# A change to a kernel

A Trainium2 kernel in Tile for eight cores. Each change is traced through the code before it is run; then its result is given, and at the end why.

## The inputs

From the reference program:

~~~python
D_MODEL = 1024
BATCH = 1
SEQ = 1024
DEPTH = 1
GRID_W = 64
D_MIX = 2 * D_MODEL
SSM_HEADS = 16
SSM_HEAD_DIM = 64
D_SSM = SSM_HEADS * SSM_HEAD_DIM
SSM_GROUPS = 2
HEADS_PER_GROUP = SSM_HEADS // SSM_GROUPS
D_STATE = 128
D_CONV = 5
CHUNK = 128
CONV_DIM = D_SSM + 2 * SSM_GROUPS * D_STATE
NA_HEADS = 16
NA_HEAD_DIM = 64
D_NA = NA_HEADS * NA_HEAD_DIM
NA_MAX_ROWS = 8
NA_COLS = 16
D_FF = 4 * D_MODEL
PROJ_DIM = D_SSM + CONV_DIM + 2 * SSM_HEADS + 3 * D_NA
EPS = 1e-5
kernel_name = "hymba_ssd_natten_sqrelu_block"
_drawn_inputs = setup_float32
def setup_float32(seed: int = 0) -> dict:
    key = jax.random.key(0)
    ks = jax.random.split(key, 20)
    f32 = jnp.float32
    L = DEPTH
    nrm = lambda k, shape, s: jax.random.normal(k, shape, f32) * s
    dt0 = jnp.exp(jax.random.uniform(ks[4], (L, 2, SSM_HEADS), f32, np.log(1e-3), np.log(1e-1)))
    dt_bias = dt0 + jnp.log(-jnp.expm1(-dt0))
    a_log = jnp.log(jax.random.uniform(ks[5], (L, 2, SSM_HEADS), f32, 1.0, 16.0))
    return {
        "x": jax.random.normal(ks[0], (BATCH, SEQ, D_MODEL), f32),
        "norm_mix_w": 1.0 + nrm(ks[1], (L, D_MODEL), 0.02),
        "w_in": nrm(ks[2], (L, D_MODEL, PROJ_DIM), D_MODEL ** -0.5),
        "conv_w": nrm(ks[3], (L, D_CONV, CONV_DIM), D_CONV ** -0.5),
        "conv_b": nrm(ks[6], (L, CONV_DIM), 0.02),
        "dt_bias_fwd": dt_bias[:, 0],
        "dt_bias_bwd": dt_bias[:, 1],
        "a_log_fwd": a_log[:, 0],
        "a_log_bwd": a_log[:, 1],
        "d_skip": 1.0 + nrm(ks[7], (L, SSM_HEADS), 0.02),
        "ssm_norm_w": 1.0 + nrm(ks[8], (L, D_SSM), 0.02),
        "q_norm_w": 1.0 + nrm(ks[9], (L, NA_HEAD_DIM), 0.02),
        "k_norm_w": 1.0 + nrm(ks[10], (L, NA_HEAD_DIM), 0.02),
        "rel_pos_bias": nrm(ks[11], (L, NA_HEADS, 2 * NA_MAX_ROWS - 1, 2 * NA_COLS - 1), 0.1),
        "w_out": nrm(ks[12], (L, D_MIX, D_MODEL), D_MIX ** -0.5),
        "norm_mlp_w": 1.0 + nrm(ks[13], (L, D_MODEL), 0.02),
        "w_mlp_in": nrm(ks[14], (L, D_MODEL, D_FF), D_MODEL ** -0.5),
        "w_mlp_out": nrm(ks[15], (L, D_FF, D_MODEL), D_FF ** -0.5),
    }
def setup_float32(seed=0):
    import zlib
    import numpy as np
    out = dict(_drawn_inputs(seed))
    spreads = {}
    factors = {'norm_mix_w': 2.885,
     'conv_b': 2.881,
     'd_skip': 8.0,
     'ssm_norm_w': 5.012,
     'q_norm_w': 8.0,
     'k_norm_w': 8.0,
     'rel_pos_bias': 6.867,
     'norm_mlp_w': 3.349}
    for name, (base, spread) in spreads.items():
        noise = np.random.default_rng([zlib.crc32(name.encode()), seed]).standard_normal(out[name].shape)
        drawn = base * np.exp(spread * noise) if base else spread * noise
        out[name] = __import__('jax').numpy.asarray(drawn.astype(out[name].dtype))
    for name, factor in factors.items():
        out[name] = (out[name] * factor).astype(out[name].dtype)
    return out
def setup_inputs():
    return {k: jnp.asarray(v).astype(jnp.bfloat16) for k, v in setup_float32(0).items()}
~~~

## The kernel

This version passes the check below. Parts that the changes do not touch are left out, as marked.

~~~python
from concourse import mybir, bass
F32, BF, H16 = mybir.dt.float32, mybir.dt.bfloat16, mybir.dt.float16
AF = mybir.ActivationFunctionType
OP = mybir.AluOpType
AX = mybir.AxisListType
EPS = 1e-5
CORES = ("core_a", "core_b", "hbm")
def input_shard_spec():
    return {
        "rel_pos_bias": (None, CORES, None, None),
        "dt_bias_fwd": (None, CORES),
        "dt_bias_bwd": (None, CORES),
# ... lines 13 to 16 left out
def kernel(tc, ins, outs):
    nc = tc.nc
    G = [list(range(8))]
# ... lines 20 to 22 left out
    with es:
        es.enter_context(nc.allow_non_contiguous_dma(reason="column slices of weights"))
        P0 = es.enter_context(tc.tile_pool(name="p0", bufs=1, side="left"))
        DR = es.enter_context(tc.tile_pool(name="dram", bufs=1, space=bass.MemoryType.DRAM))
        PS = es.enter_context(tc.psum_pool(name="ps", bufs=1))
        def pst(shape, dtype=F32, tag="g", bufs=3):
            return PS.tile(shape, dtype, tag=tag, bufs=bufs, name=tag)
        es1 = contextlib.ExitStack()
        P1 = es1.enter_context(tc.tile_pool(name="p1", bufs=1, side="left"))
# ... lines 32 to 34 left out
        PN = esn.enter_context(tc.tile_pool(name="pn", bufs=1, side="right"))
        es2 = contextlib.ExitStack()
        P2 = es2.enter_context(tc.tile_pool(name="p2", bufs=1, side="right"))
# ... lines 38 to 52 left out
        def load_w(s, base):
            n = 132 if s == "v" else 128
            w = P1.tile([128, 8, n], BF, name="w_" + s)
            dq.dma_start(out=w[:, :, 0:128],
                         in_=w_in_d[0, :, bass.ds(pid * 128 + base, 128)].rearrange("(k p) n -> p k n", p=128))
            wseg[s] = w
        load_w("xs", 1024)
# ... lines 60 to 71 left out
        dtb = P0.tile([128, 4], BF, name="dtb")
        alog = P0.tile([128, 4], BF, name="alog")
        dsk = P0.tile([128, 1], BF, name="dsk")
        for d, nm in enumerate(("fwd", "bwd")):
            dq.dma_start(out=dtb[:, 2 * d:2 * d + 2], in_=ins["dt_bias_" + nm][0, :].partition_broadcast(128))
            dq.dma_start(out=alog[:, 2 * d:2 * d + 2], in_=ins["a_log_" + nm][0, :].partition_broadcast(128))
# ... lines 78 to 81 left out
        for i, nm in enumerate(("q_norm_w", "k_norm_w")):
            dq.dma_start(out=rowsB[30 + i:31 + i, :].rearrange("o (r d) -> o r d", d=64),
                         in_=ins[nm][0:1, :].unsqueeze(1).to_broadcast([1, 2, 64]))
        load_w("k", 3616)
        load_w("q", 2592)
        wv = wseg["v"]
# ... lines 88 to 93 left out
        bcr = P2.tile([128, 8, 2, 128], BF, name="bcr")
        esb = contextlib.ExitStack()
        cb_ = esb.enter_context(tc.collective(replica_groups=G, shared_outs=[bcr[:]], sems=1))
        (sb_,) = cb_.sems
        def const(cmp, cm, pat, name):
            t = P0.tile([128, 128], BF, name=name)
            nc.gpsimd.memset(t[:], 1.0)
            nc.gpsimd.affine_select(out=t[:], in_=t[:], pattern=[[pat, 128]], compare_op=cmp, fill=0.0,
                                    base=0, channel_multiplier=cm)
            return t
        identb = const(OP.is_equal, 1, -1, "identb")
        nc.scalar.preload_act_table_set("silu_and_others")
# ... lines 106 to 112 left out
        hT = P1.tile([128, 8, 1028], H16, name="hT")
        nc.gpsimd.memset(hT[:, :, 0:2], 0.0)
        nc.gpsimd.memset(hT[:, :, 1026:1028], 0.0)
        gpid = nc.gpsimd.partition_id()
        nc.gpsimd.dma_start(out=zr[:, 64:994], in_=ins["rel_pos_bias"][0].rearrange("h a b -> (h a b)").unsqueeze(0))
        Tr = P1.tile([64, 15, 48], BF, name="Tr")
        nc.vector.memset(Tr[:], 0.0)
        sel = P1.tile([64, 4, 128], BF, name="sel")
        nc.vector.memset(sel[:], 0.0)
        sela = P1.tile([64, 128], BF, name="sela")
        nc.vector.memset(sela[:], 0.0)
        mcol = P1.tile([64, 3, 32], BF, name="mcol")
        nc.vector.memset(mcol[:], 0.0)
        mrow = P1.tile([64, 4, 11], BF, name="mrow")
        nc.vector.memset(mrow[:], 0.0)
        for ii in range(4):
            if ii:
                nc.vector.memset(mrow[:, ii, 0:ii], -1e30)
            if ii < 3:
                nc.vector.memset(mrow[:, ii, ii + 8:11], -1e30)
        tri_le = const(OP.is_ge, -1, 1, "tri_le")
        tri_ge = const(OP.is_ge, 1, -1, "tri_ge")
        ones = P0.tile([128, 128], BF, name="ones")
        nc.vector.memset(ones[:], 1.0)
# ... lines 137 to 142 left out
        one_t = P0.tile([128, 1], F32, name="one_t")
        nc.vector.memset(one_t[:], 1.0)
        u = P2.tile([128, 1028], BF, name="u")
# ... lines 146 to 150 left out
        def sumsq(t, eng):
            if eng == "a":
                junk = P1.tile([128, 1024], BF, tag="junka", bufs=1, name="junka")
                nc.scalar.activation(out=junk[:], in_=xt[t][:], func=AF.Square, accum_out=ss[:, t:t + 1])
            else:
                junk = P1.tile([128, 1024], BF, tag="junkv", bufs=1, name="junkv")
                nc.vector.tensor_tensor_reduce(out=junk[:], in0=xt[t][:], in1=xt[t][:], scale=1.0, scalar=0.0,
                                               op0=OP.mult, op1=OP.add, accum_out=ss[:, t:t + 1])
            nc.gpsimd.tensor_scalar(rs[:, t:t + 1], ss[:, t:t + 1], 1.0 / 1024, EPS, op0=OP.mult, op1=OP.add)
            nc.gpsimd.tensor_tensor(out=rs[:, t:t + 1], in0=rs[:, t:t + 1], in1=nhalf[:], op=OP.pow)
        def scale_h(t):
            nc.vector.tensor_scalar(hs[t][:], xt[t][:], rs[:, t:t + 1], None, op0=OP.mult)
        def transp(t, tps):
            tt = t % 4
            for k in range(8):
                nc.tensor.transpose(tps[k // 2][:, k % 2, tt * 128:tt * 128 + 128], hs[t][:, k * 128:k * 128 + 128], identh[:])
        def evac(half, tps):
            for k in (0, 4, 1, 5, 2, 6, 3, 7):
                dst = hT[:, k, 2 + half * 512:2 + half * 512 + 512]
                if k < 4:
                    nc.vector.tensor_scalar(dst, tps[k // 2][:, k % 2, :], pcA[:, k:k + 1], None, op0=OP.mult)
                else:
                    nc.scalar.activation(out=dst, in_=tps[k // 2][:, k % 2, :], func=AF.Copy, scale=pcA[:, k:k + 1])
        def proj(seg, half, tag="g", bufs=3):
            ps = pst([128, 512], tag=tag, bufs=bufs)
            for k in range(8):
                nc.tensor.matmul(ps[:], lhsT=wseg[seg][:, k, :], rhs=hT[:, k, 2 + half * 512:2 + half * 512 + 512],
                                 start=(k == 0), stop=(k == 7))
            return ps
        def tpbanks():
            return [pst([128, 2, 512], H16) for _ in range(3)] + [pst([128, 2, 512], H16, tag="pv", bufs=1)]
        tps = tpbanks()
# ... lines 183 to 185 left out
        transp(0, tps)
        sumsq(2, "a")
        scale_h(1)
        transp(1, tps)
        sumsq(3, "v")
        pA = pst([128, 8], BF, tag="pt", bufs=1)
        nc.tensor.transpose(pA[:], rowsA[0:8, :], identb[0:8, 0:8])
        pcA = P0.tile([128, 24], F32, name="pcA")
        scale_h(2)
        nc.vector.tensor_copy(pcA[:, 0:8], pA[:])
        transp(2, tps)
        scale_h(3)
        transp(3, tps)
        sumsq(4, "a")
# ... lines 200 to 219 stand in the diff
            nc.tensor.transpose(pB[:, 0:32], rowsB[:], identb[0:32, 0:32])
            nc.tensor.transpose(pB[:, 32:48], rowsC[:], identb[0:16, 0:16])
            nc.vector.tensor_copy(pcB[:], pB[:, 0:32])
            nc.vector.tensor_copy(pcA[:, 8:24], pB[:, 32:48])
        diags = P2.tile([128, 25, 128], BF, name="diags")
        def mkdiag(js, eng="v"):
            for j in js:
                if eng == "v":
                    nc.vector.tensor_scalar(diags[:, j, :], identb[:], pcB[:, 5 + j:6 + j], None, op0=OP.mult)
                else:
                    nc.scalar.activation(out=diags[:, j, :], in_=identb[:], func=AF.Copy, scale=pcB[:, 5 + j:6 + j])
        V = PN.tile([128, 4, 4, 128], BF, name="V")
        COL0 = (0, 8, 24, 32)
        dtr = P2.tile([128, 4, 8], F32, name="dtr")
        VT = []
        def vproj(half):
            ps = pst([128, 512], tag="s", bufs=3)
            for k in range(8):
                nc.tensor.matmul(ps[:], lhsT=wv[:, k, 0:128], rhs=hT[:, k, 2 + half * 512:2 + half * 512 + 512],
                                 start=(k == 0), stop=(k == 7))
            src = ps[:].rearrange("p (r c) -> p r c", c=64)
            for b in range(4):
                o = VT[b // 2][:, b % 2, 2 * half:2 * half + 2, :].rearrange("p a (r c) -> p (a r) c", c=32)
# ... lines 243 to 247 left out
        def vtok(b2):
            tp = pst([128, 8, 128], BF, tag="s", bufs=3)
            for i in range(8):
                nc.tensor.transpose(tp[:, i, :], VT[b2][:, i // 4, i % 4, :], identb[:])
            nc.vector.tensor_copy(V[:, 2 * b2:2 * b2 + 2, :, :].rearrange("p a b c -> p (a b) c"), tp[:])
        tps = tpbanks()
        scale_h(4)
        xsp0 = proj("xs", 0, "s", 3)
        sz = P2.tile([128, 1024], BF, name="sz")
        transp(4, tps)
        sumsq(6, "a")
        scale_h(5)
        transp(5, tps)
        sumsq(7, "v")
        sa = scr[:]
        for h in range(2):
            src = bass.AP(sa.tensor, sa.offset + 64 + h * 465 - 16, [[1, 16], [31, 15], [1, 48]])
            nc.gpsimd.dma_start(out=Tr[h * 32:h * 32 + 16, :, :], in_=src)
        scale_h(6)
        nc.vector.tensor_copy(u[:, 2:514], xsp0[:])
        transp(6, tps)
        scale_h(7)
        zp0 = proj("z", 0, "s", 3)
        transp(7, tps)
        nc.scalar.activation(out=sz[:, 0:512], in_=zp0[:], func=AF.Silu)
        evac(1, tps)
        VT += [P1.tile([128, 2, 4, 128], BF, tag="h", bufs=4, name="VT") for _ in range(2)]
        vproj(0)
        param_cols()
# ... lines 277 to 285 stand in the diff
        nc.vector.tensor_copy(u[:, 514:1026], xsp1[:])
        mkdiag(range(15, 25))
        for b2 in range(2):
            ps = pst([128, 2, 132])
            for b in range(2):
                s = 2 * b2 + b
                for k in range(8):
# ... lines 293 to 319 stand in the diff
        for s in range(4):
            for j in range(5):
                nc.tensor.matmul(cp[:, s, :], lhsT=diags[:, 5 + 4 * j + s, :], rhs=ubc[:, s, j:j + 128],
                                 start=(j == 0), stop=(j == 4))
        for s in range(4):
            isC, g = s // 2, s % 2
            nc.scalar.activation(out=bcs[:, 4 * g:4 * g + 4, isC, :], in_=cp[:, s, :].unsqueeze(1).to_broadcast([128, 4, 128]),
                                 func=AF.Silu, bias=pcB[:, 1 + s:2 + s])
        xsT = P2.tile([128, 1024], BF, name="xsT")
        for half in range(2):
            cp = pst([128, 512], tag="s", bufs=3)
            for j in range(5):
# ... lines 332 to 358 stand in the diff
        nc.vector.tensor_scalar(dskd[:], identb[:], dskf[:], None, op0=OP.mult)
        qw8 = P0.tile([128, 1], F32, name="qw8")
        nc.vector.tensor_scalar(qw8[:], pcB[:, 30:31], pcB[:, 31:32], 0.125, op0=OP.mult, op1=OP.mult)
        kT = PN.tile([128, 1024], H16, name="kT")
        def qk_norm(s, half, ps):
            sq = PN.tile([128, 512], BF, tag="sq", bufs=2, name="sq")
            nc.scalar.activation(out=sq[:], in_=ps[:], func=AF.Square)
            return sq
        def qk_fin(s, half, ps, sq):
            sps = pst([128, 512], tag="s", bufs=3)
            nc.tensor.matmul(sps[:], lhsT=bd[:], rhs=sq[:], start=True, stop=True)
            ln = PN.tile([128, 512], F32, tag="sb", bufs=2, name="ln")
            nc.scalar.activation(out=sps[:], in_=sps[:], func=AF.Ln, scale=1.0 / 64, bias=eps_t[:])
            nc.scalar.activation(out=ln[:], in_=sps[:], func=AF.Exp, scale=-0.5)
            if s == "k":
                nc.vector.scalar_tensor_tensor(out=kT[:, half * 512:half * 512 + 512], in0=ps[:], scalar=qw8[:],
                                               in1=ln[:], op0=OP.mult, op1=OP.mult)
            else:
                for h in range(2):
                    r = slice(h * 64, h * 64 + 64)
                    for ah in range(2):
                        cs = slice(256 * ah, 256 * ah + 256)
                        nc.vector.tensor_tensor(
# ... lines 382 to 402 stand in the diff
            for c in range(8):
                src = xsT[:, c * 128:c * 128 + 128] if s == "xs" else bcr[:, c, 0, :]
                nc.tensor.transpose(tp[:, c, :], src, identb[:])
# ... lines 406 to 438 stand in the diff
        def state_unit(d, g4):
            order = list(range(8)) if d == 0 else list(range(7, -1, -1))
            ps = pst([128, 4, 128])
            for n4 in range(4):
                if g4 * 4 + n4 < 7:
                    c = order[g4 * 4 + n4]
                    nc.tensor.matmul(ps[:, n4, :], lhsT=tok["B"][:, c, :], rhs=xdec[:, c, d, :], start=True, stop=True)
            for n4 in range(4):
                idx = g4 * 4 + n4
                if idx == 7:
                    continue
                c, cn = order[idx], order[idx + 1]
                for h in range(2):
                    hh = slice(h * 64, h * 64 + 64)
                    nc.vector.scalar_tensor_tensor(out=Hs[:, cn, d, hh], in0=Hs[:, c, d, hh],
                                                   scalar=cd[:, 2 * d + h, c:c + 1], in1=ps[:, n4, hh],
                                                   op0=OP.mult, op1=OP.add)
# ... lines 456 to 462 stand in the diff
            nc.tensor.matmul(yp[:], lhsT=dskd[:], rhs=xsT[:, hf * 512:hf * 512 + 512], start=True, stop=False,
                             skip_group_check=True)
            for h in range(2):
# ... lines 466 to 474 stand in the diff
                                    in1=sz[:, hf * 512:hf * 512 + 512].rearrange("p (a b) -> p a b", b=128), op=OP.mult)
        s_na = P0.tile([128, 8, 128], BF, name="s_na")
        s_naf = s_na[:].rearrange("p a b -> p (a b)")
        st = {}
        R0, NR, ER = (0, 0, 4, 8), (8, 11, 11, 8), (4, 0, 0, 0)
        prs = [PN.tile([128, 384], H16, name="pr%d" % i) for i in range(3)]
        for p_ in prs:
            nc.gpsimd.memset(p_[:, 352:384], 0.0)
        def na_scores(i):
            a, b = divmod(i, 4)
            n = NR[a] * 32
            bt = (0, 1, 1, 2)[b]
            S = pst([128, 384], tag="s", bufs=3)
# ... lines 488 to 490 left out
            tab = TB[:, bt, :, :] if a in (1, 2) else TU[:, bt, ER[a]:ER[a] + 8, :]
            nm = PN.tile([128, 1], F32, tag="nm", bufs=4, name="nm")
            nc.vector.tensor_tensor_reduce(out=S[:, 0:n], in0=S[:, 0:n], in1=tab.rearrange("p a b -> p (a b)"), scale=-1.0,
                                           scalar=3e38, op0=OP.add, op1=OP.min, accum_out=nm[:])
            st[i] = [S, nm]
        def na_exp(i):
# ... lines 497 to 499 left out
            sm = PN.tile([128, 1], F32, tag="sm", bufs=4, name="sm")
            nc.scalar.activation(out=pr[:, 0:n], in_=sb[:, 0:n], func=AF.Exp, scale=-1.0, bias=nm[:], accum_out=sm[:])
            st[i] = [pr, sm]
        def na_diag(i):
            pr, sm = st[i]
            ri = PN.tile([128, 1], F32, tag="ri", bufs=4, name="ri")
            nc.vector.reciprocal(ri[:], sm[:])
            dg = PN.tile([128, 128], H16, tag="dg", bufs=3, name="dg")
            nc.vector.tensor_scalar(dg[:], identh[:], ri[:], None, op0=OP.mult)
            st[i] = [pr, dg]
        def na_pt(i):
            pr, dg = st[i]
            nk = (2, 3, 3, 2)[i // 4]
            pt = pst([128, 3, 128], tag="pt", bufs=1)
            for kk in range(nk):
                nc.tensor.matmul(pt[:, kk, :], lhsT=pr[:, kk * 128:kk * 128 + 128], rhs=dg[:], start=True, stop=True)
            pts = PN.tile([128, 3, 128], H16, tag="pts", bufs=2, name="pts")
            nc.scalar.copy(pts[:, 0:nk, :], pt[:, 0:nk, :])
            st[i] = pts
        def na_pv(i):
            a, b = divmod(i, 4)
            if b == 0:
                st["pv"] = pst([128, 4, 128], tag="pv", bufs=1)
            pv, pts = st["pv"], st[i]
            nk = (2, 3, 3, 2)[a]
            for kk in range(nk):
                nc.tensor.matmul(pv[:, b, :], lhsT=V[:, b, R0[a] // 4 + kk, :], rhs=pts[:, kk, :],
                                 start=(kk == 0), stop=(kk == nk - 1))
            if b == 3:
                for h in range(2):
                    r = slice(h * 64, h * 64 + 64)
                    nc.vector.tensor_copy(s_naf[r, a * 256:a * 256 + 256].rearrange("p (r b c) -> p b r c", b=4, c=16),
                                          pv[r, :, h * 64:h * 64 + 64].rearrange("p b (r c) -> p b r c", c=16))
        def na_step(n, fill=()):
            if n + 3 < 16:
                na_scores(n + 3)
            if n + 2 < 16 and n + 2 >= 0:
                na_diag(n + 2)
            if 0 <= n + 1 < 16:
                na_pt(n + 1)
            for f in fill:
                f()
            if n + 3 < 16:
# ... lines 543 to 583 stand in the diff
        r_ss = P0.tile([128, 8, 128], BF, name="r_ss")
# ... lines 585 to 591 stand in the diff
        w2 = [W2.tile([128, 4, 1024], BF, name="w2_%d" % q) for q in range(8)]
        gate = DR.tile([2, 16], BF, name="gate")
        def load_w2(qs):
            for q in qs:
                nc.sync.dma_start(out=w2[q][:],
                                  in_=ins["w_mlp_out"][0, 512 * q:512 * q + 512, :].rearrange("(k p) n -> p k n", p=128))
        P3 = es.enter_context(tc.tile_pool(name="p3", bufs=1, side="left", reuse_waits="tile"))
        with esy:
            i1 = cc.remote_dma_broadcast_einops(r_ss[:], s_ss[:], remote_sem=s1, rearrange="R p S f -> S p R f")
# ... lines 601 to 613 stand in the diff
                for r in range(4):
                    nc.tensor.matmul(gp[:, g, :], lhsT=ones[:], rhs=sqs[:, 4 * g + r, :], start=(r == 0), stop=(r == 3))
            gr = P3.tile([128, 2, 128], F32, name="gr")
            nc.scalar.activation(out=gr[:], in_=gp[:], func=AF.Ln, scale=1.0 / 512, bias=eps_t[:])
            grb = P3.tile([128, 2, 128], BF, name="grb")
# ... lines 619 to 634 stand in the diff
            i0 = cc.remote_dma_broadcast_einops(r_na[:], s_na[:], remote_sem=s0, rearrange="R p S f -> S p R f")
            cc.wait_inc(s0, i0, acquire=[r_na[:]])
            nc.sync.dma_start(out=gate[1:2, :], in_=r_na[0:1, 0, 0:16])
            load_w2(range(2, 8))
            P3b = es.enter_context(tc.tile_pool(name="p3b", bufs=1, side="left", reuse_waits="tile"))
            x2 = P3b.tile([128, 1024], F32, name="x2")
            x2b = P3b.tile([128, 1024], BF, name="x2b")
            s2_ = P3b.tile([128, 2], F32, name="s2_")
            h2T = P3b.tile([128, 8, 128], BF, name="h2T")
            def na_out(ch):
                cs = slice(ch * 512, ch * 512 + 512)
                for r in range(8):
                    nc.tensor.matmul(op_[ch][:], lhsT=r_na[:, r, :], rhs=wo[:, 8 + r, cs], start=False, stop=(r == 7))
                nc.vector.tensor_tensor(out=x2b[:, cs], in0=op_[ch][:], in1=xrow[:, cs], op=OP.add)
            def x2_transp(ch):
                for q in range(2):
                    tp = pst([128, 2, 128], BF, tag="s", bufs=3)
# ... lines 652 to 654 left out
                    for kk in range(2):
                        k = ch * 4 + q * 2 + kk
                        if q == 0:
                            nc.vector.tensor_scalar(h2T[:, k, :], tp[:, kk, :], pcA[:, 8 + k:9 + k], None, op0=OP.mult)
                        else:
                            nc.scalar.activation(out=h2T[:, k, :], in_=tp[:, kk, :], func=AF.Copy, scale=pcA[:, 8 + k:9 + k])
# ... lines 661 to 664 left out
            for ch in range(2):
                cs = slice(ch * 512, ch * 512 + 512)
                nc.vector.tensor_tensor(out=x2[:, cs], in0=op_[ch][:], in1=xrow[:, cs], op=OP.add)
# ... lines 668 to 670 left out
            nc.vector.tensor_tensor(out=rs2[:], in0=s2_[:, 0:1], in1=s2_[:, 1:2], op=OP.add)
            nc.vector.tensor_scalar(rs2[:], rs2[:], 1.0 / 1024, EPS, op0=OP.mult, op1=OP.add)
            nc.vector.reciprocal(rs2[:], rs2[:])
        es0.close()
        P4 = es.enter_context(tc.tile_pool(name="p4", bufs=1, side="right", reuse_waits="tile"))
        gat = [P4.tile([128, 8, n], BF, name="gat%d" % i) for i, n in enumerate((384, 256, 256, 128))]
        uT = P4.tile([128, 32, 128], BF, name="uT")
        for m4 in range(8):
            ps = pst([128, 4, 128])
            for mm in range(4):
                m = m4 * 4 + mm
                for k in range(8):
                    nc.tensor.matmul(ps[:, mm, :], lhsT=w1[k][:, m * 128:m * 128 + 128], rhs=h2T[:, k, :],
                                     start=(k == 0), stop=(k == 7))
            rl = P4.tile([128, 4, 128], F32, tag="rl", bufs=2, name="rl")
            nc.scalar.activation(out=rl[:], in_=ps[:], func=AF.Relu)
            nc.vector.tensor_tensor(out=uT[:, m4 * 4:m4 * 4 + 4, :], in0=rl[:], in1=rl[:], op=OP.mult)
        pieces = ((0, 384), (384, 256), (640, 256), (896, 128))
        with tc.collective(replica_groups=G, shared_outs=[g[:] for g in gat], sems=4) as cc:
            for (c0, n), g, sem in zip(pieces, gat, cc.sems):
                cs = slice(c0, c0 + n)
                ps = pst([128, n])
                for m in range(32):
                    nc.tensor.matmul(ps[:], lhsT=uT[:, m, :], rhs=w2[m // 4][:, m % 4, cs], start=(m == 0), stop=(m == 31))
                ob = P4.tile([128, n], BF, name="ob%d" % c0)
                nc.vector.scalar_tensor_tensor(out=ob[:], in0=ps[:], scalar=rs2[:], in1=x2[:, cs],
                                               op0=OP.mult, op1=OP.add)
                inc = cc.remote_dma_broadcast_einops(g[:], ob[:], remote_sem=sem, repeat="R p f -> S p R f")
                cc.wait_inc(sem, inc, acquire=[g[:]])
                nc.sync.dma_start(out=outs[0][0].rearrange("(r p) d -> p r d", p=128)[:, :, cs], in_=g[:])
        mfront.close()
~~~

## The check

Each version is built for the chip and then run in the instruction-level simulator with its race detector on. The run must end, and the outputs must be finite and agree with the reference within bounds. A version can fail by a data race, a semaphore race, a deadlock, NaN or inf, wrong values, a read of memory that it has not written, or a refusal by the build. The simulator fills memory that was never written with NaN and refuses most reads of bytes that still belong to an earlier tile. Tile gives a tile its slot at its first write; tiles of one tag take their slots in the order in which the code first writes them, while other ready work may be reordered; a deadlock over slots is found when the kernel is built. The race detector takes semaphore waits and drains, with what follows from them, as order. Queue order serves between TensorE's matmuls and transposes, except in the row-tile case below; on another engine it does not order a compute instruction's write after an earlier compute instruction's read, whatever the distance. It also counts as data races, when nothing orders them, two engines on one PSUM bank and 32-partition quadrant, reads included; two matmuls from different row tiles of one tiling mode into one bank and quadrant; and two Pool instructions in which different Q7 cores both read or both write the same 16 partitions, the cores being counted from each operand's start partition. A wait on an engine's compute instruction covers its earlier compute instructions. Most reads of SBUF or PSUM bytes last written under another tensor's name are refused, padding included.

## Change 1, to the kernel above

~~~diff
--- before.py
+++ after.py
@@ -200,20 +200,6 @@
         sumsq(5, "a")
         evac(0, tps)
         nc.gpsimd.dma_start(out=scr[:], in_=zr[:])
-        def asel(ap, pat, op, fill, base, cm):
-            nc.gpsimd.affine_select(out=ap, in_=ap, pattern=pat, compare_op=op, fill=fill, base=base, channel_multiplier=cm)
-        for h in range(2):
-            r = slice(h * 32, h * 32 + 16)
-            asel(sel[r], [[-16, 4], [1, 128]], OP.not_equal, 1.0, -15 - 64 * h, 1)
-            asel(sela[r, h * 64:h * 64 + 64], [[0, 4], [1, 16]], OP.not_equal, 1.0, -15, 1)
-            asel(mcol[r, 0, :], [[1, 32]], OP.is_ge, -1e30, -7, 1)
-            asel(mcol[r, 0, 16:32], [[-1, 16]], OP.is_ge, -1e30, 6, -1)
-            asel(mcol[r, 1, :], [[1, 32]], OP.is_ge, -1e30, -15, 1)
-            asel(mcol[r, 1, :], [[-1, 32]], OP.is_ge, -1e30, 30, -1)
-            asel(mcol[r, 2, 0:16], [[1, 16]], OP.is_ge, -1e30, -23, 1)
-            asel(mcol[r, 2, :], [[-1, 32]], OP.is_ge, -1e30, 38, -1)
-        gt = const(OP.is_gt, 1, -1, "gt")
-        lt = const(OP.is_gt, -1, 1, "lt")
         pcB = P0.tile([128, 32], F32, name="pcB")
         def param_cols():
             pB = pst([128, 48], BF, tag="pt", bufs=1)
@@ -277,9 +263,43 @@
         mkdiag(range(0, 5))
         for d in range(2):
             nc.gpsimd.tensor_copy(wv[:, :, 128 + 2 * d:130 + 2 * d], wbc[:, :, bass.ds(gpid * 2 + 512 + 16 * d, 2)])
+        def small(name, dtype=F32, n=8):
+            return P2.tile([128, 4, n], dtype, name=name)
+        nz, e1, l1, dt_, ea = small("nz"), small("e1"), small("l1"), small("dt_"), P2.tile([128, 4], F32, name="ea")
+        loga, dec, cd, dd = small("loga", BF), small("dec"), small("cd"), small("dd")
+        ebase = P2.tile([128, 4], F32, name="ebase")
+        nc.gpsimd.memset(ebase[:], 2.718281828459045)
+        nc.gpsimd.tensor_copy(ea[:], alog[:])
+        nc.gpsimd.tensor_tensor(out=ea[:], in0=ebase[:], in1=ea[:], op=OP.pow)
+        dps = pst([128, 8, 4])
+        for c in range(8):
+            for k in range(8):
+                nc.tensor.matmul(dps[:, c, :], lhsT=hT[:, k, 2 + c * 128:2 + c * 128 + 128], rhs=wv[:, k, 128:132],
+                                 start=(k == 0), stop=(k == 7))
+        nc.vector.tensor_tensor(out=dtr[:], in0=dps[:].rearrange("p c j -> p j c"),
+                                in1=dtb[:].unsqueeze(2).to_broadcast([128, 4, 8]), op=OP.add)
+        nc.vector.scalar_tensor_tensor(out=nz[:], in0=dtr[:], scalar=-1.0, in1=dtr[:], op0=OP.mult, op1=OP.min)
+        def asel(ap, pat, op, fill, base, cm):
+            nc.gpsimd.affine_select(out=ap, in_=ap, pattern=pat, compare_op=op, fill=fill, base=base, channel_multiplier=cm)
+        for h in range(2):
+            r = slice(h * 32, h * 32 + 16)
+            asel(sel[r], [[-16, 4], [1, 128]], OP.not_equal, 1.0, -15 - 64 * h, 1)
+            asel(sela[r, h * 64:h * 64 + 64], [[0, 4], [1, 16]], OP.not_equal, 1.0, -15, 1)
+            asel(mcol[r, 0, :], [[1, 32]], OP.is_ge, -1e30, -7, 1)
+            asel(mcol[r, 0, 16:32], [[-1, 16]], OP.is_ge, -1e30, 6, -1)
+            asel(mcol[r, 1, :], [[1, 32]], OP.is_ge, -1e30, -15, 1)
+            asel(mcol[r, 1, :], [[-1, 32]], OP.is_ge, -1e30, 30, -1)
+            asel(mcol[r, 2, 0:16], [[1, 16]], OP.is_ge, -1e30, -23, 1)
+            asel(mcol[r, 2, :], [[-1, 32]], OP.is_ge, -1e30, 38, -1)
+        gt = const(OP.is_gt, 1, -1, "gt")
+        lt = const(OP.is_gt, -1, 1, "lt")
         qbd = PN.tile([128, 4, 4, 2, 64], H16, name="qbd")
         nc.gpsimd.memset(qbd[:], 0.0)
         mkdiag(range(5, 15), "a")
+        nc.scalar.preload_act_table_set("natural_log_exp_and_others")
+        nc.scalar.activation(out=e1[:], in_=nz[:], func=AF.Exp)
+        nc.scalar.activation(out=l1[:], in_=e1[:], func=AF.Ln, bias=one_t[:])
+        nc.scalar.preload_act_table_set("silu_and_others")
         ppid = nc.tensor.partition_id()
         ubc = P2.tile([128, 4, 132], BF, name="ubc")
         xsp1 = proj("xs", 1, "s", 3)
@@ -293,27 +313,49 @@
                     nc.tensor.matmul(ps[:, b, :], lhsT=wbc[:, k, s * 128:s * 128 + 128], rhs=hT[:, k, bass.ds(ppid * 128, 132)],
                                      start=(k == 0), stop=(k == 7))
             nc.vector.tensor_copy(ubc[:, 2 * b2:2 * b2 + 2, :], ps[:])
+        nc.vector.scalar_tensor_tensor(out=dt_[:], in0=dtr[:], scalar=0.0, in1=l1[:], op0=OP.max, op1=OP.add)
+        nc.vector.scalar_tensor_tensor(out=loga[:], in0=dt_[:], scalar=-1.0,
+                                       in1=ea[:].unsqueeze(2).to_broadcast([128, 4, 8]), op0=OP.mult, op1=OP.mult)
+        triA = P2.tile([128, 4, 128], BF, name="triA")
+        oneA = P2.tile([128, 4, 128], BF, name="oneA")
+        for j in range(4):
+            nc.vector.tensor_scalar(triA[:, j, :], (gt, lt)[j // 2][:], ea[:, j:j + 1], -1.0, op0=OP.mult, op1=OP.mult)
+            nc.vector.tensor_scalar(oneA[:, j, :], ones[:], ea[:, j:j + 1], -1.0, op0=OP.mult, op1=OP.mult)
+        R, Ed = [], []
+        Wd = [P2.tile([128, 8, 128], BF, name="W%d" % h) for h in range(2)]
+        Dt = [P2.tile([128, 8, 128], BF, name="Dt%d" % h) for h in range(2)]
+        def mk_R(j):
+            r = P2.tile([128, 8, 128], BF, name="R%d" % j)
+            nc.gpsimd.tensor_tensor(out=r[:], in0=dt_[:, j, :].unsqueeze(2).to_broadcast([128, 8, 128]),
+                                    in1=(tri_le, tri_ge)[j // 2][:].unsqueeze(1).to_broadcast([128, 8, 128]), op=OP.mult)
+            R.append(r)
+            Ed.append(P2.tile([128, 8, 128], BF, name="E%d" % j))
+        def mk_Dt(h):
+            nc.gpsimd.tensor_tensor(out=Dt[h][:], in0=R[h][:], in1=R[2 + h][:], op=OP.add)
         zp1 = proj("z", 1, "s", 3)
         nc.scalar.activation(out=sz[:, 512:1024], in_=zp1[:], func=AF.Silu)
         TU = PN.tile([128, 3, 12, 32], BF, name="TU")
         TB = PN.tile([128, 3, 11, 32], BF, name="TB")
-        mr = PN.tile([128, 11], F32, name="mr")
+        mr = PN.tile([128, 107], F32, name="mr")
         def bias_table():
-            mp = pst([128, 11], tag="pt", bufs=1)
+            mp = pst([128, 107], tag="pt", bufs=1)
             for ii in range(4):
-                nc.tensor.matmul(mp[:], lhsT=sel[:, ii, :], rhs=mrow[:, ii, :], start=(ii == 0), stop=(ii == 3))
+                nc.tensor.matmul(mp[:, 0:11], lhsT=sel[:, ii, :], rhs=mrow[:, ii, :], start=(ii == 0), stop=(ii == 3))
+            nc.tensor.matmul(mp[:, 11:107], lhsT=sela[:], rhs=mcol[:].rearrange("p a b -> p (a b)"), start=True, stop=True)
             nc.vector.tensor_copy(mr[:], mp[:])
+            for uu in range(2):
+                tps = pst([128, 6, 48], tag="s", bufs=3)
+                for ii in range(4):
+                    nc.tensor.matmul(tps[:], lhsT=sel[:, ii, :], rhs=Tr[:, 3 - ii + 6 * uu:9 - ii + 6 * uu, :],
+                                     start=(ii == 0), stop=(ii == 3))
+                for bt in range(3):
+                    off = 16 - 8 * bt
+                    nc.vector.tensor_tensor(out=TU[:, bt, 6 * uu:6 * uu + 6, :], in0=tps[:, :, off:off + 32],
+                                            in1=mr[:, 11 + 32 * bt:43 + 32 * bt].unsqueeze(1).to_broadcast([128, 6, 32]),
+                                            op=OP.add)
             for bt in range(3):
-                tps = pst([128, 12, 32], tag="s", bufs=3)
-                off = 16 - 8 * bt
-                for ii in range(4):
-                    nc.tensor.matmul(tps[:], lhsT=sel[:, ii, :], rhs=Tr[:, 3 - ii:15 - ii, off:off + 32],
-                                     start=(ii == 0), stop=False)
-                nc.tensor.matmul(tps[:], lhsT=sela[:], rhs=mcol[:, bt, :].unsqueeze(1).to_broadcast([64, 12, 32]),
-                                 start=False, stop=True)
-                nc.vector.tensor_copy(TU[:, bt, :, :], tps[:])
                 nc.gpsimd.tensor_tensor(out=TB[:, bt, :, :], in0=TU[:, bt, 0:11, :],
-                                        in1=mr[:].unsqueeze(2).to_broadcast([128, 11, 32]), op=OP.add)
+                                        in1=mr[:, 0:11].unsqueeze(2).to_broadcast([128, 11, 32]), op=OP.add)
         bias_table()
         bcs = P2.tile([128, 8, 2, 128], BF, name="bcs")
         cp = pst([128, 4, 128])
@@ -332,27 +374,11 @@
                 nc.tensor.matmul(cp[:], lhsT=diags[:, j, :], rhs=u[:, half * 512 + j:half * 512 + j + 512],
                                  start=(j == 0), stop=(j == 4))
             nc.scalar.activation(out=xsT[:, half * 512:half * 512 + 512], in_=cp[:], func=AF.Silu, bias=pcB[:, 0:1])
-        dps = pst([128, 8, 4])
-        for c in range(8):
-            for k in range(8):
-                nc.tensor.matmul(dps[:, c, :], lhsT=hT[:, k, 2 + c * 128:2 + c * 128 + 128], rhs=wv[:, k, 128:132],
-                                 start=(k == 0), stop=(k == 7))
-        nc.vector.tensor_tensor(out=dtr[:], in0=dps[:].rearrange("p c j -> p j c"),
-                                in1=dtb[:].unsqueeze(2).to_broadcast([128, 4, 8]), op=OP.add)
+        for j in range(4):
+            mk_R(j)
         vproj(1)
+        nc.scalar.preload_act_table_set("natural_log_exp_and_others")
         incb = cb_.remote_dma_broadcast_einops(bcr[:], bcs[:], remote_sem=sb_, rearrange="R p S i f -> S p R i f")
-        def small(name, dtype=F32, n=8):
-            return P2.tile([128, 4, n], dtype, name=name)
-        nz, e1, l1, dt_, ea = small("nz"), small("e1"), small("l1"), small("dt_"), P2.tile([128, 4], F32, name="ea")
-        loga, dec, cd = small("loga", BF), small("dec"), small("cd")
-        nc.scalar.preload_act_table_set("natural_log_exp_and_others")
-        nc.scalar.activation(out=ea[:], in_=alog[:], func=AF.Exp)
-        nc.vector.scalar_tensor_tensor(out=nz[:], in0=dtr[:], scalar=-1.0, in1=dtr[:], op0=OP.mult, op1=OP.min)
-        nc.scalar.activation(out=e1[:], in_=nz[:], func=AF.Exp)
-        nc.scalar.activation(out=l1[:], in_=e1[:], func=AF.Ln, bias=one_t[:])
-        nc.vector.scalar_tensor_tensor(out=dt_[:], in0=dtr[:], scalar=0.0, in1=l1[:], op0=OP.max, op1=OP.add)
-        nc.vector.scalar_tensor_tensor(out=loga[:], in0=dt_[:], scalar=-1.0,
-                                       in1=ea[:].unsqueeze(2).to_broadcast([128, 4, 8]), op0=OP.mult, op1=OP.mult)
         dskf = P0.tile([128, 1], F32, name="dskf")
         nc.vector.tensor_copy(dskf[:], dsk[:])
         dskd = P0.tile([128, 128], BF, name="dskd")
@@ -382,21 +408,16 @@
                             out=qbd[r, 2 * half + ah, :, h, :].rearrange("p b (r c) -> p r b c", c=16),
                             in0=ps[r, cs].rearrange("p (r b c) -> p r b c", b=4, c=16),
                             in1=ln[r, cs].rearrange("p (r b c) -> p r b c", b=4, c=16), op=OP.mult)
-        R, Wd, Ed = [], [], []
-        for j in range(4):
-            tri = (tri_le, tri_ge)[j // 2]
-            r = P2.tile([128, 8, 128], BF, name="R%d" % j)
-            nc.gpsimd.tensor_tensor(out=r[:], in0=loga[:, j, :].unsqueeze(2).to_broadcast([128, 8, 128]),
-                                    in1=tri[:].unsqueeze(1).to_broadcast([128, 8, 128]), op=OP.mult)
-            R.append(r)
-            Wd.append(P2.tile([128, 8, 128], BF, name="W%d" % j))
-            Ed.append(P2.tile([128, 8, 128], BF, name="E%d" % j))
-        def seg_unit(j, hf):
-            m = (gt, lt)[j // 2]
-            for lh, o in ((m, Wd[j]), (ones, Ed[j])):
-                ps = pst([128, 4, 128])
-                nc.tensor.matmul(ps[:], lhsT=lh[:], rhs=R[j][:, hf * 4:hf * 4 + 4, :], start=True, stop=True)
-                nc.scalar.activation(out=o[:, hf * 4:hf * 4 + 4, :], in_=ps[:], func=AF.Exp)
+        def seg_unit(h, hf, tag="g", bufs=3):
+            ps = pst([128, 4, 128], tag=tag, bufs=bufs)
+            for d in range(2):
+                nc.tensor.matmul(ps[:], lhsT=triA[:, 2 * d + h, :], rhs=R[2 * d + h][:, hf * 4:hf * 4 + 4, :],
+                                 start=(d == 0), stop=(d == 1))
+            nc.scalar.activation(out=Wd[h][:, hf * 4:hf * 4 + 4, :], in_=ps[:], func=AF.Exp)
+        def e_unit(j, hf, tag="g", bufs=3):
+            ps = pst([128, 4, 128], tag=tag, bufs=bufs)
+            nc.tensor.matmul(ps[:], lhsT=oneA[:, j, :], rhs=R[j][:, hf * 4:hf * 4 + 4, :], start=True, stop=True)
+            nc.scalar.activation(out=Ed[j][:, hf * 4:hf * 4 + 4, :], in_=ps[:], func=AF.Exp)
         tok = {}
         def tok_unit(s):
             tp = pst([128, 8, 128], BF)
@@ -406,33 +427,27 @@
             o = P2.tile([128, 8, 128], BF, name="tok_" + s)
             nc.scalar.copy(o[:], tp[:])
             tok[s] = o
-        xdt = P2.tile([128, 8, 2, 128], BF, name="xdt")
         xdec = P2.tile([128, 8, 2, 128], BF, name="xdec")
         def decay_unit():
-            ps = pst([128, 2, 4, 8])
+            ps = pst([128, 2, 4, 8], tag="pt", bufs=1)
             for d, m in enumerate((gt, lt)):
                 nc.tensor.matmul(ps[:, 0, 2 * d:2 * d + 2, :], lhsT=m[:], rhs=loga[:, 2 * d:2 * d + 2, :], start=True, stop=True)
             nc.tensor.matmul(ps[:, 1, :, :], lhsT=ones[:], rhs=loga[:], start=True, stop=True)
             nc.scalar.activation(out=dec[:], in_=ps[:, 0, :, :], func=AF.Exp)
             nc.scalar.activation(out=cd[:], in_=ps[:, 1, :, :], func=AF.Exp)
-        def xdt_unit():
-            for d in range(2):
-                for h in range(2):
-                    j = 2 * d + h
-                    o = xdt[:, :, d, h * 64:h * 64 + 64]
-                    nc.vector.tensor_tensor(out=o, in0=tok["xs"][:, :, h * 64:h * 64 + 64],
-                                            in1=dt_[:, j, :].unsqueeze(2).to_broadcast([128, 8, 64]), op=OP.mult)
-                    nc.gpsimd.tensor_tensor(out=xdec[:, :, d, h * 64:h * 64 + 64], in0=o,
-                                            in1=dec[:, j, :].unsqueeze(2).to_broadcast([128, 8, 64]), op=OP.mult)
-        CB = [P2.tile([128, 8, 128], BF, name="CB%d" % d) for d in range(2)]
+            nc.vector.tensor_tensor(out=dd[:], in0=dec[:], in1=dt_[:], op=OP.mult)
+        def xdec_unit(d):
+            for h in range(2):
+                nc.gpsimd.tensor_tensor(out=xdec[:, :, d, h * 64:h * 64 + 64], in0=tok["xs"][:, :, h * 64:h * 64 + 64],
+                                        in1=dd[:, 2 * d + h, :].unsqueeze(2).to_broadcast([128, 8, 64]), op=OP.mult)
         def cb_unit(hf):
             ps = pst([128, 4, 128])
             for c4 in range(4):
                 c = hf * 4 + c4
                 nc.tensor.matmul(ps[:, c4, :], lhsT=bcr[:, c, 0, :], rhs=bcr[:, c, 1, :], start=True, stop=True)
-            for d, tri in enumerate((tri_le, tri_ge)):
-                nc.vector.tensor_tensor(out=CB[d][:, hf * 4:hf * 4 + 4, :], in0=ps[:],
-                                        in1=tri[:].unsqueeze(1).to_broadcast([128, 4, 128]), op=OP.mult)
+            for h in range(2):
+                nc.vector.tensor_tensor(out=Dt[h][:, hf * 4:hf * 4 + 4, :], in0=ps[:],
+                                        in1=Dt[h][:, hf * 4:hf * 4 + 4, :], op=OP.mult)
         Hs = P2.tile([128, 8, 2, 128], BF, name="Hs")
         nc.vector.memset(Hs[:, 0, 0, :], 0.0)
         nc.vector.memset(Hs[:, 7, 1, :], 0.0)
@@ -456,7 +471,7 @@
         def cs_unit(j, eng):
             eng.tensor_tensor(out=Ed[j][:], in0=Ed[j][:], in1=bcr[:, :, 1, :], op=OP.mult)
         def m_unit(j, eng=nc.vector):
-            eng.tensor_tensor(out=Wd[j][:], in0=Wd[j][:], in1=CB[j // 2][:], op=OP.mult)
+            eng.tensor_tensor(out=Wd[j][:], in0=Wd[j][:], in1=Dt[j][:], op=OP.mult)
         s_ss = P0.tile([128, 8, 128], BF, name="s_ss")
         def y_unit(hf):
             yp = pst([128, 4, 128])
@@ -466,9 +481,9 @@
                 hh = slice(h * 64, h * 64 + 64)
                 for c4 in range(4):
                     c = hf * 4 + c4
+                    nc.tensor.matmul(yp[hh, c4, :], lhsT=tok["xs"][:, c, hh], rhs=Wd[h][:, c, :],
+                                     start=False, stop=False, skip_group_check=True)
                     for d in range(2):
-                        nc.tensor.matmul(yp[hh, c4, :], lhsT=xdt[:, c, d, hh], rhs=Wd[2 * d + h][:, c, :],
-                                         start=False, stop=False, skip_group_check=True)
                         nc.tensor.matmul(yp[hh, c4, :], lhsT=Hs[:, c, d, hh], rhs=Ed[2 * d + h][:, c, :],
                                          start=False, stop=(d == 1), skip_group_check=True)
             nc.vector.tensor_tensor(out=s_ss[:, hf * 4:hf * 4 + 4, :], in0=yp[:],
@@ -543,41 +558,49 @@
                 na_exp(n + 3)
             if n >= 0:
                 na_pv(n)
-        prev = None
-        for idx, (s, half) in enumerate((("k", 0), ("q", 0), ("k", 1), ("q", 1))):
-            ps = proj(s, half)
-            cur = (s, half, ps, qk_norm(s, half, ps))
-            if idx == 0:
-                tok_unit("xs")
-                decay_unit()
-            if prev:
-                qk_fin(*prev)
-            prev = cur
-            if idx == 1:
-                xdt_unit()
+        def qk_proj(s_, half):
+            ps = proj(s_, half)
+            return s_, half, ps, qk_norm(s_, half, ps)
+        for h in range(2):
+            mk_Dt(h)
+        k0 = qk_proj("k", 0)
+        e_unit(0, 0, "pv", 1)
+        q0 = qk_proj("q", 0)
+        qk_fin(*k0)
+        e_unit(0, 1, "pv", 1)
+        tok_unit("xs")
+        decay_unit()
+        qk_fin(*q0)
+        xdec_unit(0)
+        xdec_unit(1)
+        k1 = qk_proj("k", 1)
+        vtok(0)
+        e_unit(2, 0, "pv", 1)
         na_step(-3)
-        vtok(0)
-        qk_fin(*prev)
+        q1 = qk_proj("q", 1)
+        qk_fin(*k1)
+        e_unit(2, 1, "pv", 1)
         vtok(1)
+        cb_.wait_inc(sb_, incb, acquire=[bcr[:]])
+        esb.close()
+        cs_unit(0, nc.gpsimd)
+        cs_unit(2, nc.gpsimd)
         es1.close()
         W1B = es.enter_context(tc.tile_pool(name="w1b", bufs=1, side="left", reuse_waits="tile"))
         w1 = [W1B.tile([128, 4096], BF, name="w1_%d" % k) for k in range(8)]
         for k in range(8):
             nc.sync.dma_start(out=w1[k][:], in_=ins["w_mlp_in"][0, 128 * k:128 * k + 128, :])
-        cb_.wait_inc(sb_, incb, acquire=[bcr[:]])
-        esb.close()
         fills = [
-            [lambda: tok_unit("B"), lambda: cb_unit(0)],
-            [lambda: seg_unit(0, 0), lambda: cb_unit(1)],
-            [lambda: seg_unit(0, 1), lambda: state_unit(0, 0), lambda: cs_unit(0, nc.gpsimd)],
-            [lambda: seg_unit(2, 0), lambda: m_unit(0)],
-            [lambda: seg_unit(2, 1), lambda: state_unit(1, 0), lambda: cs_unit(2, nc.gpsimd)],
-            [lambda: seg_unit(1, 0), lambda: m_unit(2)],
-            [lambda: seg_unit(1, 1), lambda: state_unit(0, 1), lambda: cs_unit(1, nc.gpsimd)],
-            [lambda: seg_unit(3, 0), lambda: m_unit(1, nc.gpsimd)],
-            [lambda: seg_unit(3, 1), lambda: state_unit(1, 1), lambda: cs_unit(3, nc.gpsimd)],
-            [lambda: m_unit(3)],
-            [lambda: y_unit(0)],
+            [lambda: tok_unit("B"), lambda: cb_unit(0), lambda: qk_fin(*q1)],
+            [lambda: e_unit(1, 0), lambda: cb_unit(1)],
+            [lambda: e_unit(1, 1), lambda: state_unit(0, 0), lambda: cs_unit(1, nc.gpsimd)],
+            [lambda: e_unit(3, 0), lambda: state_unit(1, 0)],
+            [lambda: e_unit(3, 1), lambda: state_unit(0, 1), lambda: cs_unit(3, nc.gpsimd)],
+            [lambda: seg_unit(0, 0), lambda: state_unit(1, 1)],
+            [lambda: seg_unit(0, 1)],
+            [lambda: seg_unit(1, 0), lambda: m_unit(0)],
+            [lambda: seg_unit(1, 1)],
+            [lambda: m_unit(1), lambda: y_unit(0)],
             [lambda: y_unit(1)],
         ]
         r_na = P0.tile([128, 8, 128], BF, name="r_na")
@@ -585,7 +608,7 @@
         esy = contextlib.ExitStack()
         cc = esy.enter_context(tc.collective(replica_groups=G, shared_outs=[r_na[:], r_ss[:]], sems=2))
         s0, s1 = cc.sems
-        for n in range(-2, 10):
+        for n in range(-2, 9):
             na_step(n, fills[n + 2])
         es2.close()
         W2 = es.enter_context(tc.tile_pool(name="w2", bufs=1, side="left", reuse_waits="tile"))
@@ -601,13 +624,11 @@
             cc.wait_inc(s1, i1, acquire=[r_ss[:]])
             nc.sync.dma_start(out=gate[0:1, :], in_=r_ss[0:1, 0, 0:16])
             load_w2(range(0, 2))
+            na_step(9)
             na_step(10)
+            na_step(11)
             sqs = P3.tile([128, 8, 128], BF, tag="sqs", bufs=1, name="sqs")
-            nc.gpsimd.tensor_tensor(out=sqs[:], in0=r_ss[:], in1=r_ss[:], op=OP.mult)
-            gw = P3.tile([128, 8, 128], BF, name="gw")
-            for r in range(8):
-                nc.gpsimd.tensor_scalar(gw[:, r, :], r_ss[:, r, :], pcA[:, 16 + r:17 + r], None, op0=OP.mult)
-            na_step(11)
+            nc.vector.tensor_tensor(out=sqs[:], in0=r_ss[:], in1=r_ss[:], op=OP.mult)
             na_step(12)
             gp = pst([128, 2, 128])
             for g in range(2):
@@ -619,16 +640,19 @@
             nc.scalar.activation(out=grb[:], in_=gr[:], func=AF.Exp, scale=-0.5)
             na_step(13)
             gn = P3.tile([128, 8, 128], BF, name="gn")
-            for g in range(2):
-                nc.vector.tensor_tensor(out=gn[:, 4 * g:4 * g + 4, :], in0=gw[:, 4 * g:4 * g + 4, :],
-                                        in1=grb[:, g, :].unsqueeze(1).to_broadcast([128, 4, 128]), op=OP.mult)
+            def mk_gn(rs_):
+                for r in rs_:
+                    nc.vector.scalar_tensor_tensor(out=gn[:, r, :], in0=r_ss[:, r, :], scalar=pcA[:, 16 + r:17 + r],
+                                                   in1=grb[:, r // 4, :], op0=OP.mult, op1=OP.mult)
             na_step(14)
+            mk_gn(range(0, 4))
             op_ = [pst([128, 512]) for _ in range(2)]
             def ss_out(ch):
                 for r in range(8):
                     nc.tensor.matmul(op_[ch][:], lhsT=gn[:, r, :], rhs=wo[:, r, ch * 512:ch * 512 + 512],
                                      start=(r == 0), stop=False)
             na_step(15)
+            mk_gn(range(4, 8))
             ss_out(0)
             ss_out(1)
             esn.close()
~~~

### Trace

1. Hunks in order.
 - `asel` calls and `gt`/`lt` leave their early place.
 - They return after `dps`. `small` tiles, `ea` (Pool pow), `dps` (tag g), `dtr`, `nz` and the Exp/Ln pair also move up.
 - `dt_`, `loga`, new `triA`, `oneA`, `Wd` x2, `Dt` x2, `mk_R` and `mk_Dt` appear. `mr`/`mp` widen to 107 columns, and `TU` is built in two halves.
 - The old `dps` and softplus block goes. R now holds dt, built by `mk_R` before `vproj(1)`.
 - `seg_unit` sums both directions, and `e_unit` takes tags g or pv. `xdt` and `CB` go, `dd` and `xdec_unit` come, and decay moves to tag pt.
 - `m_unit` and `y_unit` use the merged matrix.
 - The q/k sequence, the bcr wait and the fills are rearranged; the loop becomes -2..8.
 - `sqs` moves to Vector; `gw` goes and `mk_gn` comes.

2. Does merging the directions keep the mathematics? `gt = const(OP.is_gt, 1, -1, ...)` keeps p>i, and `tri_le` keeps p<=t. For d=0 the sum runs over i<p<=t, nonempty only for t>i. For d=1 it runs over t<=p<i, nonempty only for t<i. The supports are disjoint, so one Exp of the two-matmul sum gives the right decay on each side and 1 on the diagonal. `Dt[h] = R[h] + R[2 + h]` is dt_fwd for s<t, dt_bwd for s>t and their sum for s=t. That equals the old sum of two tri-masked products with `xdt`. The factor -ea moved from `loga` into `triA`/`oneA`. Exponents stay at or below zero, so Exp cannot overflow.

3. Does the bf16 split lose too much? Formerly R was a bf16 product. Now dt and ea are each rounded to bf16, products accumulating in fp32 PSUM. That is one more rounding of about 2^-9 relative, in an exponent whose large magnitudes already give small weights. The effect is of bf16 size.

4. Is `ea` right on Pool? `ea` is a copy of `alog`, then `in0=ebase, in1=ea, op=OP.pow` gives e^alog, where alog lies near [0, 2.78]. All operands are SBUF at partition 0, and each core rereads only its own partitions. `sumsq` uses the same tensor-exponent form. `ebase` is memset first, and `alog` comes by DMA. Legal and written.

5. Does the early `dps` have its inputs? `evac(1, tps)` precedes it, so both halves of hT are written. The two Pool copies fill `wv` 128..131. Each of the eight columns groups ends before the next starts, so clearing bits of the bank harms none. `one_t` exists before `l1`. The `tps` of half 1 are released by `evac(1)`, so a g slot comes free.

6. Moved `asel`: the memsets of `sel`, `sela` and `mcol` still precede, and the first readers are in `bias_table`, later. `gt`/`lt` are first read by `triA`, also later. Closed.

7. `bias_table` indices: ii=0, uu=0 reads Tr rows 3..8; ii=3, uu=1 reads 6..11; ii=0, uu=1 reads 9..14, inside 15. The tile is 6*48*4 = 1152 bytes, one bank. Offsets 16, 8, 0 plus 32 end at 48. mr columns are 11..42, 43..74, 75..106, all from `mp[:, 11:107]`, which is 3*32 = 96 wide. The second `start=True` in `mp` comes after the first group's stop; data stays. Vector has one PSUM input per add, and Pool reads only SBUF. Closed.

8. PSUM slots of tag g, in code order: k0, q0, tok xs, k1 (written after `qk_fin(*k0)`, the tok xs copy and `qk_fin(*q0)`), q1, then tok B and cb(0) (both written after `qk_fin(*k1)`), then e_unit(1,0), written after `qk_fin(*q1)`. cb(0) drains once `Dt` exists, and `mk_Dt` is issued before k0. No write waits for a later release.

9. Tags pv, pt and s: four `e_unit` calls pass through pv one at a time, each drained by ACT, before the first `na_pv` at n=0. `decay_unit` takes pt after `mp` and before `na_pt(0)`. In step n=-2, S1 holds one s slot while `qk_fin(*q1)` takes another; its in-place Ln and Exp drain it before anything on PE needs it. `sq` with two buffers: k1 reuses k0's slot after its finish, q1 reuses q0's.

10. Does `na_step(-3)` read keys too early? It is issued before `qk_fin(*k1)`. Block a=0 has R0=0, NR=8, hence tokens 0..511, the half written by k0; its queries are `qbd[:, 0]`, from q0. The score matmul itself is left out. Block a=1 starts at n=1, after k1's finish. Block a=2 needs q half 1, first at n=5, while `qk_fin(*q1)` is at n=-2.

11. `qk_fin(*q1)` now follows `es1.close()`. It reads `ps` (PSUM), `sq` and `ln` (PN), `eps_t` and `bd`, and writes `qbd` (PN). Is `bd` in P1? Its allocation is in omitted lines, so this cannot be decided; `eps_t` is already used long after. Other P1 readers (`vtok`, projections, `bias_table`) precede the close.

12. bcr: `wait_inc(..., acquire=[bcr[:]])` now precedes `cs_unit(0)` and `cs_unit(2)`, the first readers. The send stays earlier than the wait, so no core waits on its own later send. The increment and semaphore are unchanged.

13. Fills by hand: e(0,·) and e(2,·) precede cs(0), cs(2). Fill 2 writes e(1,1) then cs(1); fill 4 e(3,1) then cs(3). tok B is in fill 0 and `xdec` earlier, before state(0,0) in fill 2; the last state is in fill 5. seg(0,1) is in fill 6, m(0) fill 7, seg(1,1) fill 8, m(1) then y(0) fill 9, y(1) fill 10. There are 11 fills for range(-2, 9), then steps 9..15 follow, none missing. In `y_unit`, the dskd matmul with start covers all 512 columns first; the 64-column parts are column tiles with full K, not row tiles.

14. Space: P2 gains triA and oneA (2048 bytes), Dt (4096), dd and ebase (144), and loses two W (4096), xdt (4096), CB (4096). It shrinks. PN grows 384 bytes. P3 loses gw.

15. `mk_gn`: `grb` is written before step 13, and `r // 4` picks the right group. Rows 0..3 and 4..7 are written before `ss_out(0)`. All operands are SBUF with an fp32 pointer scalar, which the Trainium skill's Vector page allows. `sqs` precedes `gp`.

16. Forecast: no printed line fails. The riskiest new access is the late `qk_fin(*q1)` past `es1.close()`. Its printed pools outlive that close, and its PSUM slot is freed in fill 0; `bd`'s pool stays unseen. A pass is expected.

Verdict before the run: it passes the check (chance of passing: 82 in 100).

### Result

The version passed the check.

## Why change 1 passed

A near version failed with a data race:

~~~text
concourse.bass_interp.WorkerRaceCondition: Worker process crashed during simulation: 4 (exit code 1), 5 (exit code 1), 8 (exit code 1)
Worker 4 raised bass_rust.RaceCondition: Multi-core race on bcr_178: prior op issued by core 4, current op issued by core 3 (detected on core 3)
READ(bcr_178) without proper synchronization with prior op WRITE(bcr_178) that updates collective_0_88 to 2, but this READ only waited on collective_0_88 >= 0.
[cut]
~~~

From that version to this one:

~~~diff
--- before.py
+++ after.py
@@ -582,4 +582,6 @@
         e_unit(2, 1, "pv", 1)
         vtok(1)
+        cb_.wait_inc(sb_, incb, acquire=[bcr[:]])
+        esb.close()
         cs_unit(0, nc.gpsimd)
         cs_unit(2, nc.gpsimd)
@@ -589,6 +591,4 @@
         for k in range(8):
             nc.sync.dma_start(out=w1[k][:], in_=ins["w_mlp_in"][0, 128 * k:128 * k + 128, :])
-        cb_.wait_inc(sb_, incb, acquire=[bcr[:]])
-        esb.close()
         fills = [
             [lambda: tok_unit("B"), lambda: cb_unit(0), lambda: qk_fin(*q1)],
~~~

The place that could most easily have broken is the first local read of `bcr`, which the other cores fill by `cb_.remote_dma_broadcast_einops(bcr[:], bcs[:], remote_sem=sb_, ...)`. The change moves two of its readers, `cs_unit(0, nc.gpsimd)` and `cs_unit(2, nc.gpsimd)`, ahead of `es1.close()`; each multiplies by `bcr[:, :, 1, :]`.

What keeps it right is that `cb_.wait_inc(sb_, incb, acquire=[bcr[:]])` moves with them and stands just before. `wait_inc` only declares the coming count, and it makes only those reads of `bcr` wait that the code writes after it. That is the deciding rule; it comes from the tools' source, and the message agrees with it.

In the near version the declaration stood after the `w1` loads, behind both `cs_unit` calls. The message shows the result: a read of `bcr_178` on core 3 that "only waited on collective_0_88 >= 0" against core 4's remote write, which raises that semaphore to 2. The message does not name the reading instruction; it is one of those two `cs_unit` calls, since the differing lines only move the declaration and `esb.close()`, and nothing else that they cross reads `bcr`. In the kernel before the change every `cs_unit` ran from `fills`, after the declaration.

On a chip. No chip run of this version is shown, and a pass in the simulator leaves that open.

The trace in hindsight. Step 12 decided it: it places the `wait_inc` before `cs_unit(0)` and `cs_unit(2)`, "the first readers". Its remark "no core waits on its own later send" holds, since the send is written before the declaration and so before the reads of `bcr` that wait for the count; `wait_inc` itself holds no engine by default.

Step 8 holds: recounted in code order, tag g goes to k0, q0, tok xs, k1, q1, tok B and cb(0), and each reuse is written after the release that it needs. Step 5's "eight columns groups" are eight groups of four columns, and `bcr` is unaffected.

Step 10 rested on the left-out score matmul, step 11 on the unseen pool of `bd`; the pass settles both for the simulator. One phrase of step 2 is inexact: `loga` keeps its factor -ea for `decay_unit`, and it is `R` that lost the factor to `triA` and `oneA`. No step's conclusion is false.

To carry over. When a change moves a reader of a remotely filled buffer earlier, check that the `wait_inc` naming that buffer in `acquire=` is still written before that reader, since the declaration protects only later accesses.
